# A change to a kernel

A Trainium2 kernel in raw Bass. Each change is traced through the code before it is run; then its result is given, and at the end why.

## The inputs

From the reference program:

~~~python
D_MODEL = 1024
BATCH = 1
SEQ = 256
DEPTH = 2
HEAD_DIM = 64
N_HEADS = 4
MIX_WIDTH = N_HEADS * HEAD_DIM
N_BRANCH = 4
NORM_EPS = 1e-6
MASK_VALUE = -1e30
SB_QBLOCK = 128
RWKV_DECAY_LORA = 64
RWKV_AAA_LORA = 64
RWKV_MV_LORA = 32
RWKV_GATE_LORA = 128
RWKV_GN_EPS = 64e-5
MOBA_BLOCK = 256
MOBA_TOPK = 3
MOBA_QCHUNK = 32
ROPE_THETA = 500000.0
ROPE_DIM = HEAD_DIM // 4
HGRN_CHUNK = 16
D_FF = -(-(8 * D_MODEL) // (3 * 256)) * 256
SB_COLS = 3 * MIX_WIDTH
RWKV_COLS = 3 * MIX_WIDTH + RWKV_DECAY_LORA + RWKV_AAA_LORA + RWKV_GATE_LORA
MOBA_COLS = 3 * MIX_WIDTH
HGRN_COLS = 4 * MIX_WIDTH
SB_OFF = 0
RWKV_OFF = SB_OFF + SB_COLS
MOBA_OFF = RWKV_OFF + RWKV_COLS
HGRN_OFF = MOBA_OFF + MOBA_COLS
GATE_OFF = HGRN_OFF + HGRN_COLS
IN_COLS = GATE_OFF + N_BRANCH * D_MODEL
DEPTH_2 = 1
GRID_W = 64
CTX_LEN = 256
MLA_HEADS = 8
QK_NOPE = 128
QK_ROPE = 64
V_DIM = 128
Q_LORA = 384
KV_LORA = 256
ROPE_BASE = 10000.0
ROPE_PAIRS = QK_ROPE // 4
Q_BLOCK = 128
ML_HEADS = 4
def setup_inputs(seed=0):
    out = dict(first_inputs(seed))
    for name, value in second_inputs(seed + 1).items():
        if name != "x":
            out[name + "_2"] = value
    return out
def setup_inputs(seed=0):
    import zlib
    import numpy as np
    out = dict(_drawn_inputs(seed))
    spreads = {}
    factors = {'rwkv_k_k': 5.491,
     'rwkv_gn_w': 5.96,
     'rwkv_gn_b': 6.034,
     'rwkv_v0': 5.82,
     'hgrn_gn_g': 6.109,
     'final_g': 2.674,
     'ctx_2': 3.308,
     'b_mod_2': 3.99,
     'norm1_2': 8.0,
     'q_norm_2': 8.0,
     'w_uq_2': 3.894,
     'kv_norm_2': 8.0,
     'conv_b_2': 8.0,
     'ml_norm_2': 8.0,
     'ml_skip_2': 8.0,
     'norm2_2': 8.0,
     'final_norm_2': 2.803}
    for name, (base, spread) in spreads.items():
        noise = np.random.default_rng([zlib.crc32(name.encode()), seed]).standard_normal(out[name].shape)
        drawn = base * np.exp(spread * noise) if base else spread * noise
        out[name] = jnp.asarray(drawn.astype(out[name].dtype))
    for name, factor in factors.items():
        out[name] = (out[name] * factor).astype(out[name].dtype)
    return out
~~~

## The kernel

This version passes the check below. Parts that the changes do not touch are left out, as marked.

~~~python
from contextlib import ExitStack
import numpy as np
import concourse.bass as bass
from concourse import mybir
ALU = mybir.AluOpType
ACT = mybir.ActivationFunctionType
F32 = mybir.dt.float32
I32 = mybir.dt.int32
U32 = mybir.dt.uint32
AX = mybir.AxisListType.X
L = 2
DFF = 2816
# ... lines 13 to 24 left out
def constants():
    p = np.arange(128)[:, None]
    f = np.arange(128)[None, :]
    one = lambda c: np.asarray(c, np.float32) * np.ones((128, 128), np.float32)
    parts = {}
    parts["ident"] = one(p == f)
# ... lines 31 to 33 left out
    parts["rmask"] = np.concatenate([lt, le, lt, le], 1)
# ... lines 35 to 53 left out
    ch = np.arange(128) % 64
# ... lines 55 to 103 left out
CST_GROUPS = [["ident", "ones", "misc", "ge", "rmask"],
# ... lines 105 to 121 left out
class Line:
# ... lines 123 to 133 left out
    def wait_ge(self, *names):
        for name in names:
            if name is None or (not self.final and name not in self.table):
                continue
            self.wait_at(*self.table[name])
    def wait_at(self, sem, value):
        if self.seen.get(sem.name, 0) < value:
# ... lines 141 to 188 left out
    def wait_ge(self, sem, value):
        return Counted()
    def matmul(self, *a, **k):
        return Counted()
    def one(self, *a, **k):
        return Counted()
# ... lines 195 to 199 left out
def mix(mixers, fill, plan, rest=True):
    mixers, n = list(mixers), 0
    while mixers or (fill and rest):
        for gx in list(mixers) or [None]:
# ... lines 204 to 206 left out
            for _ in range(plan[min(n, len(plan) - 1)] if mixers else 1):
# ... lines 208 to 212 left out
def build(nc, a, outs, coff, ooff, ocols):
    with ExitStack() as ctx:
# ... lines 215 to 226 left out
        low = ctx.enter_context(nc.sbuf_tensor("low", [128, LOW], F32))
# ... lines 228 to 230 left out
        banks = [ctx.enter_context(nc.psum_tensor(f"ps{i}", [128, 512], F32)) for i in range(8)]
# ... lines 232 to 266 left out
        def c(name, i=None, w=128):
            g, o, n = coff[name]
            if i is None:
                return cst[g][:, o:o + n]
            return cst[g][:, o + i * w:o + (i + 1) * w]
# ... lines 272 to 274 left out
        flat = lambda z: z.rearrange("p a b -> p (a b)")
# ... lines 276 to 306 left out
        ys = [alloc(2, 256) for _ in range(3)]
# ... lines 308 to 330 left out
        mm_ = flat(R.M4)
# ... lines 332 to 348 left out
        R.D = flat(R.rp)[:, 0:1024].rearrange("p (a n) -> p a n", a=8)
        R.DT = flat(R.rp)[:, 1024:2048].rearrange("p (a n) -> p a n", a=8)
        R.X = flat(R.ene).rearrange("p (a n) -> p a n", a=8)
        R.S = alloc(2, 2, 64)
# ... lines 353 to 357 left out
        gx = [B.gates] + [alloc(8, 256) for _ in range(2)]
# ... lines 359 to 372 left out
        M.rq = flat(M.P)[:, 0:1024].rearrange("p (a n) -> p a n", a=4)
# ... lines 374 to 379 left out
        F.buf = [ralloc(2, 2048) for _ in range(3)]
# ... lines 381 to 387 left out
        sc2, gain_x, gain_c, z_col, mod_half = (alloc(8) for _ in range(5))
# ... lines 389 to 400 left out
        T.R, T.rs1, T.qrs, T.krs = T.sgz[:, 3, :], T.sgz[:, 4, :], T.sgz[:, 0, :], flat(T.sgz[:, 1:3, :])
# ... lines 402 to 407 left out
        T.buf = [ralloc_low(2, 2048) for _ in range(3)]
# ... lines 409 to 420 left out
        T.P = [alloc(2, 512) for _ in range(3)]
        T.qr = [T.P[0][:, i, :] for i in range(2)]
        T.kr = T.P[1][:, 0, 0:256]
        T.PT = [alloc(4, 256) for _ in range(3)]
# ... lines 425 to 452 left out
        E.h2t = halves(flat(E.h2))
        E.xs = alloc(8, 128)
        E.sq = flat(E.xs).rearrange("p (a n) -> p a n", a=4)
# ... lines 456 to 467 left out
        crow = flat(cc)
        top16 = flat(E.hid)
# ... lines 470 to 473 left out
        E.SGT = flat(E.bi).rearrange("p (a n) -> p a n", a=4)
        E.hT = flat(E.hid).rearrange("p (a n) -> p a n", a=8)
        E.y = [flat(E.hid) for _ in range(3)] + [flat(E.h2)[:, 0:1024]]
        E.g2b, E.fb = flat(E.SG), flat(E.Sm)
        E.ot = halves(flat(x))
        table, slot_of, bank_of = {}, {}, {}
        ps = lambda name: banks[bank_of.get(name, 0)][:, :]
        wslot = lambda name: slots[slot_of.get(name, 0)]
# ... lines 482 to 526 left out
        def sync_program(S):
            turn = {"n": 0}
            held, landed = {}, {}
            def load(name, *pieces, at=None):
# ... lines 531 to 534 left out
                S.wait_ge(held.get(i))
                for view, src in pieces:
                    S.e.dma_start(view(slots[i]), src).then_inc(s_slot[i], 16)
                    landed[i] = landed.get(i, 0) + 16
# ... lines 539 to 543 left out
            def units(l, c0, w, n):
                columns(f"{l}w{c0}", a["w_in"][l], 8, c0, w)
                for _ in range(n):
# ... lines 547 to 557 left out
                load(f"{l}b{n}", (lambda t: t[:, 0:2048], a["w_branch"][l, n]))
            def none(n):
                for _ in range(n):
                    yield
            S.e.dma_start(col[:, :], a["cols"]).then_inc(s_first, 16)
            S.e.dma_start(flat(x), a["x"]).then_inc(s_first, 16)
            for l in range(L):
                for c0, w in RP_LOADS:
                    columns(f"{l}w{c0}", a["w_in"][l], 8, c0, w)
                    if l == 0 and c0 == RP_LOADS[0][0]:
                        S.e.dma_start(cst0[:, :], a["cst0"]).then_inc(s_cst0, 16)
                if l == 0:
                    S.e.dma_start(early, a["early"]).then_inc(s_par, 16)
                    S.e.dma_start(late, a["late"]).then_inc(s_par, 16)
                    table["par"] = (s_par, 32)
                fill = [proj(l)] + [gate(l, n, ch) for n in (1, 0, 2, 3) for ch in range(2)]
                mix([none(RW_STEPS)], fill, RW_PLAN, False)
                branch(l, 1)
                mix([none(HG_STEPS), none(SB_STEPS), none(MO_STEPS)], fill, MX_PLAN)
                for n in (0, 2, 3):
                    branch(l, n)
                for half in range(2):
                    columns(f"{l}o{half}", a["w_out"][l], 8, 512 * half, 512)
                for m, j in enumerate(FJOBS):
                    if l == 0 and m % 2 and 2 < m < 27:
                        modulation_part((m - 3) // 2)
                    if j[0] == "f" and j[2] == 0:
                        load(fname(l, j), (lambda t: t, a["w_ffn_up"][l, j[1]]))
                    if j[0] == "d" and j[2] == 0:
                        half, kc = j[1]
                        nk = 8 if kc < 2 else 6
                        load(fname(l, j), (lambda t: t[:, 0:nk * 512],
                                           a["w_ffn_down"][l, half, :, 4096 * kc:4096 * kc + 512 * nk]))
            for nm, c0, w, N in IN2:
                for s0 in range(0, w, 512):
                    columns(f"t{nm}{s0}", a["w_in_2"], 8, c0 + s0, min(512, w - s0))
            for ch in range(2):
                columns(f"uq{ch}", a["w_uq_2"], 3, 768 * ch, 768)
            load("qkblk", (lambda t: t[:, 0:2048], a["qk_blocks"]))
            for ch in range(2):
                columns(f"ukv{ch}", a["w_ukv_2"], 2, 1024 * ch, 1024)
            for nm, c0, o in GATES2:
                columns(f"t{nm}{o}", a["w_in_2"], 8, c0 + o, 512)
            columns("to0", a["w_out_2"], 8, 0, 512)
            ring_ = [(turn["n"] + 1 + i) % NSLOT for i in range(NSLOT)]
            order = [5, 6, 7, 8] + ring_[:1] + [3, 4] + [9, 10] + ring_[1:]
            n = 0
            for g_ in range(4):
                for nm in ("gate", "up", "down"):
                    for k in range(8):
                        if n == 0:
                            S.wait_ge("cells.pe", "cells.v", "cells.a")
                        if n == 2:
                            columns("to1", a["w_out_2"], 8, 512, 512)
                        if n == 5:
                            S.wait_ge("yT7", "gates2.pe")
                        load(f"e{g_}{nm}{k}", (lambda t: t, a[f"w_e_{nm}_2"][g_, k]), at=order[n % len(order)])
                        n += 1
            for t in range(2):
                S.wait_ge(f"out{t}.v", f"out{t}.a")
                S.e.dma_start(outs[0, 128 * t:128 * t + 128, :], E.ot[:, t, :]).then_inc(s_out, 16)
            S.e.wait_ge(s_out, 32)
        def tensor_program(PE):
            turn = {"m": 0, "p": 0, "f": 0, "w": 0}
            pool = {"m": [0, 1, 2, 3, 4], "p": [5, 6, 7], "f": list(range(8)), "w": list(range(8))}
            freed = {}
            ident, ones = c("ident"), c("ones")
            def take_bank(i, made, release):
                PE.wait_ge(freed.get(i))
                bank_of[made] = i
                freed[i] = release
                return banks[i]
            def take(kind, made, release):
                which = pool[kind]
                turn[kind] += 1
                return take_bank(which[(turn[kind] - 1) % len(which)], made, release)
            def transposes(lst):
                for o, z in lst:
                    k = z.shape[0]
                    ins = PE.e.transpose(o, z, ident[0:k, 0:k])
# ... lines 638 to 643 stand in the diff
                PE.group(b[:, 0:N], [(ones, sq[:, i, :]) for i in range(n)]).then_inc(*PE(f"{name}.ss"))
            def units(l, nm, c0, w, parts):
                wt = halves(wslot(f"{l}w{c0}")[:, 0:8 * w], 8)
                PE.wait_ge(f"{l}w{c0}")
                o = 0
                for i, kind in enumerate(parts):
                    b = take("p", f"{l}{nm}{i}.ps", f"{l}{nm}{i}.out")
                    if kind == "c":
                        out = b[:, 0:256]
                        prs = [(wt[:, j, o:o + 128], B.h[:, j, :]) for j in range(8)]
                        o += 128
                    else:
                        t = int(kind)
                        out = b[:, 0:256]
                        prs = [(B.h[:, j, 128 * t:128 * t + 128], wt[:, j, o:o + 256]) for j in range(8)]
                        o += 256 if t == 1 else 0
                    PE.group(out, prs[0:4], end=False)
                    yield
                    PE.group(out, prs[4:8], first=False).then_inc(*PE(f"{l}{nm}{i}.ps"))
                    yield
                PE.mark(f"{l}w{c0}.used")
            def proj(l):
                for nm, c0, w, parts in IN1:
                    yield from units(l, nm, c0, w, parts)
            def gate(l, n, ch):
                yield from units(l, f"g{n}{ch}", gate_col(n, ch), 512, "cccc")
            def modulation():
                PE.wait_ge("cc")
                for g3 in range(3):
                    b = take_bank(5, f"mod{g3}.ps", f"mod{g3}.row")
                    for kq in range(4):
                        w = wslot(f"mod{g3}{kq}").rearrange("p (k j n) -> p k j n", k=2, j=4)
                        PE.wait_ge(f"mod{g3}{kq}")
                        for k in range(2):
                            for j in range(4):
                                ins = PE.e.matmul(b[32 * j:32 * j + 2, :], cc[:, 2 * kq + k, :], w[:, k, j, :],
                                                  start=kq == 0 and k == 0, stop=kq == 3 and k == 1)
                        ins.then_inc(*PE(f"mod{g3}{kq}.used"))
                        if kq == 3:
                            PE.mark(f"mod{g3}.ps")
                        yield
                    PE.wait_ge(f"mod{g3}.row")
                    b = take_bank(5, f"mod{g3}.t", f"mod{g3}.out")
                    transposes([(b[:, 128 * i:128 * i + 128], mrow[:, 128 * i:128 * i + 128])
                                for i in range(4)]).then_inc(*PE(f"mod{g3}.t"))
                    yield
            def rwkv(l):
                PE.wait_ge(f"{l}th", f"{l}th1")
                b = take("m", f"{l}lw.ps", f"{l}lw.out")
                for t in range(2):
                    ins = one(b[:, 256 * t:256 * t + 256], R.th[0:65, 128 * t:128 * t + 128], w2r[0:65, l, :])
                ins.then_inc(*PE(f"{l}lw.ps"))
                b = take("m", f"{l}av.ps", f"{l}av.out")
                for i in range(2):
                    ins = one(b[:, 256 * i:256 * i + 256], a2r[64:128, l, 128 * i:128 * i + 128], R.p[64:128, 6, :])
                ins.then_inc(*PE(f"{l}av.ps"))
                yield
                PE.wait_ge(f"{l}sg")
                b = take("m", f"{l}g.ps", f"{l}g")
                for i in range(2):
                    ins = one(b[:, 256 * i:256 * i + 256], g2r[:, l, 128 * i:128 * i + 128], R.sg)
                ins.then_inc(*PE(f"{l}g.ps"))
                yield
                if l:
                    PE.wait_ge(f"{l}p5")
                    b = take("m", f"{l}vv.ps", f"{l}vv")
                    PE.group(b[0:32, 0:256], [(v1r[:, i, :], R.v[:, i, :]) for i in range(2)]).then_inc(
                        *PE(f"{l}vv.ps"))
                    yield
                    PE.wait_ge(f"{l}vv")
                    b = take("m", f"{l}vg.ps", f"{l}vg")
                    for i in range(2):
                        ins = one(b[:, 256 * i:256 * i + 256], v2r[0:32, 128 * i:128 * i + 128], R.vv[0:32, :])
                    ins.then_inc(*PE(f"{l}vg.ps"))
                    yield
                PE.wait_ge(f"{l}kk2")
                b = take("m", f"{l}kn.ps", f"{l}kn")
                one(b[:, :], c("blk"), flat(R.t1)).then_inc(*PE(f"{l}kn.ps"))
                yield
                PE.wait_ge(f"{l}rk")
                b = take("m", f"{l}bo.ps", f"{l}bo")
                one(b[:, :], c("blk"), flat(R.t1)).then_inc(*PE(f"{l}bo.ps"))
# ... lines 726 to 745 left out
                for n, (hd, t) in enumerate(hc):
                    po, i = 64 * (hd % 2), hd // 2
                    b = take("m", f"{l}M{n}.ps", f"{l}M{n}")
                    for z in range(2):
                        ins = one(b[:, 256 * z:256 * z + 256], R.KB[po:po + 64, z, i, 128 * t:128 * t + 128],
                                  flat(R.AR[po:po + 64, i, t, :, :]))
# ... lines 752 to 829 left out
            def stick(l):
# ... lines 831 to 844 left out
                for pr in range(2):
# ... lines 846 to 852 left out
                    for hd in hds:
                        b, lk = bs[hd], K.lk[:, hd, :]
                        PE.e.matmul(b[:, 0:384], ge, lk, start=False, stop=False)
                        PE.e.matmul(b[:, 0:128], ident, c("negsb"), start=False, stop=False)
                        PE.e.matmul(b[:, 256:384], ident, c("negsb"), start=False, stop=False)
# ... lines 858 to 870 left out
            def moba(l):
# ... lines 872 to 879 left out
                for pr in range(2):
# ... lines 881 to 887 left out
                    for hd in hds:
                        PE.e.matmul(bs[hd][:, 0:128], ident, ng, start=False, stop=False)
                        PE.e.matmul(bs[hd][:, 256:384], ident, ng, start=False, stop=True).then_inc(*PE(f"{l}ms{hd}.ps"))
# ... lines 891 to 1011 left out
            for l in range(L):
# ... lines 1013 to 1037 left out
                for _ in range(2):
# ... lines 1039 to 1080 left out
            for m, part in PARTS:
                if m == "S":
                    sums("z1", fin_sq, 1, 256, "w")
                elif m == "M":
                    sums("fin", T.m1sq, 1, 256, "w")
                elif m == "Q":
# ... lines 1087 to 1110 left out
            for j in range(2):
                PE.wait_ge(f"qp{2 * j + 1}0")
                b = take("m", f"qr{j}.ps", f"qr{j}")
                one(b[:, :], c("arot"), flat(T.qpe[:, 2 * j:2 * j + 2, :])).then_inc(*PE(f"qr{j}.ps"))
# ... lines 1115 to 1174 left out
            def stats():
# ... lines 1176 to 1182 left out
                for _ in range(ST_LATE):
# ... lines 1184 to 1205 left out
                for y, nm, read in ((1, "bf", "lg"), (0, "bi", "gr")):
                    b = take_bank(7, f"{nm}.ps", read)
                    for d in range(2):
                        order = [0, 1, 2, 3] if d == 0 else V_ORDER
                        turned = ident if d == 0 else c("flip")
# ... lines 1211 to 1217 left out
                for d in range(2):
# ... lines 1219 to 1222 left out
                    for n, s_ in enumerate(srcs):
                        ins = one(b[:, 4 * n:4 * n + 4], s_, ident[32 * d:32 * d + 4, 32 * d:32 * d + 4])
# ... lines 1225 to 1228 left out
                one(b[:, 0:32], c("flip"), flat(T.XT[:, 1, :, :])).then_inc(*PE("gn.ps"))
# ... lines 1230 to 1241 left out
                one(b[:, 0:256], T.qk[:, i, :], T.xc[:, i, 256:512]).then_inc(*PE(f"tq{i}.ps"))
            for t in range(4):
                for hd in range(0, 4, 2):
                    b = take("m", f"v1{t}{hd}.ps", f"v1{t}{hd}")
                    for i in range(4):
                        PE.wait_ge(f"bd{2 * hd + i}")
                        ins = one(b[:, 128 * i:128 * i + 128],
                                  T.xm[:, 2 * hd + i, t // 2, 2 + 128 * (t % 2):130 + 128 * (t % 2)],
                                  T.BD[:, 2 * hd + i, :])
                    ins.then_inc(*PE(f"v1{t}{hd}.ps"))
            PE.mark("v1.pe")
            def cell(d, q):
                own, AE = 2 * q + d, T.AE[d, q]
                for hd in (q, q + 2):
                    PE.wait_ge("gn", f"tq{2 * hd + 1}", f"tq{2 * hd}")
                    b = take_bank(own, f"mb{d}{hd}.ps", f"mr{d}{hd}")
                    for t in range(2):
                        ins = one(b[:, 128 * t:128 * t + 128], stat(d, "M", t)[:, hd:hd + 1].to_broadcast([128, 128]),
                                  ident)
                    ins.then_inc(*PE(f"mb{d}{hd}.ps"))
                    if d == 0:
                        for s4 in range(0, 4, 2):
                            b_ = take_bank(4 + s4 // 2, f"sc{hd}{s4}.ps", f"sc{hd}{s4}")
                            for z in range(2):
                                ins = PE.group(b_[:, 256 * z:256 * z + 256],
                                               [(T.xc[:, 2 * hd + i, 128 * (s4 + z):128 * (s4 + z) + 128],
                                                 T.qT[:, 2 * hd + i, :]) for i in range(2)])
                            ins.then_inc(*PE(f"sc{hd}{s4}.ps"))
                    yield
                    yield
                    for t in range(2):
                        use = [0, 1] + ([2] if d == 0 and t == 0 else [2, 3] if (d == 0 or t == 0) else [3])
                        PE.wait_ge(f"ae{d}{hd}", "v1.all")
                        b = take_bank(own, f"ch{d}{hd}{t}.ps", f"ch{d}{hd}{t}")
                        PE.group(b[:, 0:257], [(AE[:, s4, 128 * t:128 * t + 128], T.v1[:, s4, hd, :])
                                               for s4 in use]).then_inc(*PE(f"ch{d}{hd}{t}.ps"))
                        yield
            mix([cell(d, q) for d, q in heads], fill, CE_PLAN, False)
            PE.mark("cells.pe")
            mix([iter(range(AHEAD))], fill, [1], False)
            for t in range(2):
                PE.wait_ge(f"hn{t}")
                for hh in range(2):
                    b = take("m", f"yt{t}{hh}.ps", f"yt{t}{hh}")
                    transposes([(b[:, 128 * i:128 * i + 128], T.hn[:, t, 512 * hh + 128 * i:512 * hh + 128 * i + 128])
                                for i in range(4)]).then_inc(*PE(f"yt{t}{hh}.ps"))
            mix([], fill, [1])
            PE.mark("gates2.pe")
            w = halves(wslot("to0")[:, 0:4096], 8)
            PE.wait_ge("to0")
            bs = [take_bank(i, f"tx{i}.ps", f"x2{i}") for i in range(4)]
            for k in range(8):
                PE.wait_ge(f"yT{k}")
                for i in range(4):
                    ins = PE.e.matmul(bs[i][:, 0:256], w[:, k, 128 * i:128 * i + 128], T.yT[:, k, :], start=k == 0,
                                      stop=k == 7)
                    if k == 7:
                        ins.then_inc(*PE(f"tx{i}.ps"))
            PE.mark("to0.used")
            w = halves(wslot("to1")[:, 0:4096], 8)
            PE.wait_ge("to1")
            bl = [take_bank(6 + t, f"lgt{t}.ps", f"logits{t}") for t in range(2)]
            def logits_of(i):
                PE.wait_ge(f"z{i}.x")
                for t in range(2):
                    ins = PE.e.matmul(bl[t][:, 0:16], E.h2[:, i, 128 * t:128 * t + 128], wrt[:, i, :], start=i == 0,
                                      stop=i == 7)
                    if i == 7:
                        ins.then_inc(*PE(f"lgt{t}.ps"))
            for i in range(4):
                b = take_bank(4 + i % 2, f"tx{4 + i}.ps", f"x2{4 + i}")
                PE.group(b[:, 0:256], [(w[:, k, 128 * i:128 * i + 128], T.yT[:, k, :]) for k in range(8)]).then_inc(
                    *PE(f"tx{4 + i}.ps"))
                if i == 3:
                    PE.mark("to1.used")
                logits_of(2 * i)
                logits_of(2 * i + 1)
            pool["m"], pool["p"] = [0, 1, 2, 3, 4], [5, 6, 7]
            b = take_bank(0, "tok.ss", "tok.sqrt")
            PE.wait_ge("sq7.x")
# ... lines 1322 to 1327 stand in the diff
            for hh in range(2):
                for t in range(2):
# ... lines 1330 to 1335 stand in the diff
            PE.wait_ge("bi0")
            one(bx[:, 0:128], ones[0:16, :], E.bi[0:16, 0, 0:128]).then_inc(*PE("bx0.ps"))
            PE.wait_ge("h211")
            def first_tokens(i):
                PE.wait_ge("Sm0")
                b = take_bank((2, 3, 6, 7)[i % 4], f"xs0{i}.ps", f"xs0{i}")
                gathered(b[:, 0:128], i, 0, 128).then_inc(*PE(f"xs0{i}.ps"))
            first_tokens(0)
            first_tokens(1)
            def slots_of_tokens():
                PE.wait_ge("bi1")
                one(bx[:, 128:512], ones[0:16, :], E.bi[0:16, 0, 128:512]).then_inc(*PE("bx.ps"))
                PE.wait_ge("bi2")
                one(by[:, :], ones[0:16, :], E.bi[0:16, 1, :]).then_inc(*PE("by.ps"))
            def tokens_of(g_, h):
                PE.wait_ge("Sm1")
                b = take_bank(h, f"xg{g_}{h}.ps", f"xg{g_}{h}")
                for i in range(4):
                    ins = gathered(b[:, 128 * i:128 * i + 128], 4 * h + i, 128 * g_, 128 * g_ + 128)
                ins.then_inc(*PE(f"xg{g_}{h}.ps"))
            def turned_weights(t):
                PE.wait_ge("SG")
                b = take_bank(4 + t, f"sgt{t}.ps", f"sgt{t}")
                transposes([(b[:, 128 * g_:128 * g_ + 128], E.SG[:, t, 128 * g_:128 * g_ + 128])
                            for g_ in range(4)]).then_inc(*PE(f"sgt{t}.ps"))
            def residual(t, hh):
                for i in range(4):
                    PE.e.matmul(banks[4 + 2 * t + hh][:, 128 * i:128 * i + 128], x[:, 4 * hh + i, 128 * t:128 * t + 128],
                                ident, start=False, stop=False)
            def row(name, bank, hh, column):
                b = take_bank(bank, f"{name}{hh}.ps", f"{name}{hh}")
                for i in range(4):
                    ins = one(b[:, 128 * i:128 * i + 128], column(4 * hh + i).to_broadcast([128, 128]), ident)
                ins.then_inc(*PE(f"{name}{hh}.ps"))
            between = {(0, "gate", i): (lambda i=i: first_tokens(i + 2)) for i in range(6)}
            between[0, "gate", 6] = slots_of_tokens
            for z in range(2):
                between[0, "up", 4 + z] = lambda z=z: turned_weights(z)
                between[0, "up", 6 + z] = lambda z=z: row("g2b", 6 + z, z, lambda i: mod[:, 40 + i, 0:1])
                for g_ in range(3):
                    between[g_, "down", z] = lambda g_=g_, z=z: tokens_of(g_ + 1, z)
                between[3, "down", z] = lambda z=z: row("fb", z, z, lambda i: pc("final_norm_2", i))
                for t in range(2):
                    between[1, "gate", 1 + 2 * t + z] = lambda t=t, z=z: residual(t, z)
            def stream(g_, nm, lhs, bs):
                for k in range(8):
                    w = wslot(f"e{g_}{nm}{k}").rearrange("p (e n) -> p e n", e=4)
                    PE.wait_ge(f"e{g_}{nm}{k}", f"xs0{k}" if (g_, nm) == (0, "gate") else None)
                    for ch in range(2):
                        for e_ in range(4):
                            ins = PE.e.matmul(bs[ch][32 * e_:32 * e_ + 32, :], lhs(k, e_),
                                              w[:, e_, 512 * ch:512 * ch + 512], start=k == 0, stop=k == 7)
                    ins.then_inc(*PE(f"e{g_}{nm}{k}.used"))
                    if (g_, nm, k) in between:
                        between[g_, nm, k]()
                    if g_ and nm == "gate" and k == 0:
                        combine(g_ - 1)
            def last_down(bs):
                for ch in range(2):
                    for n in range(4):
                        ld = f"e3down{4 * ch + n}"
                        w = wslot(ld).rearrange("p (k e n) -> p k e n", k=2, e=4)
                        PE.wait_ge(ld)
                        for z in range(2):
                            k = 2 * n + z
                            for e_ in range(4):
                                ins = PE.e.matmul(bs[ch][32 * e_:32 * e_ + 32, :], E.hT[:, k, 32 * e_:32 * e_ + 32],
                                                  w[:, z, e_, :], start=k == 0, stop=k == 7)
                        ins.then_inc(*PE(f"{ld}.used"))
                        if (3, "down", 4 * ch + n) in between:
# ... lines 1406 to 1411 stand in the diff
                    for t in range(2):
                        PE.wait_ge(f"y{g_}{ch}", "sgt0", "sgt1")
                        if g_ == 0:
                            take_bank(4 + 2 * t + ch, f"acc{t}{ch}.ps", f"os{t}{ch}")
                        ins = PE.e.matmul(banks[4 + 2 * t + ch][:, :], E.SGT[:, g_, 128 * t:128 * t + 128],
                                          E.y[g_][:, 512 * ch:512 * ch + 512], start=g_ == 0, stop=g_ == 3)
                        if g_ == 3:
                            ins.then_inc(*PE(f"acc{t}{ch}"))
            for g_ in range(4):
                mine = lambda k, e_: E.xs[:, k, 32 * e_:32 * e_ + 32]
                if g_:
                    PE.wait_ge(f"xg{g_}1")
                bs = [take_bank(ch, f"eg{g_}{ch}.ps", f"eg{g_}{ch}") for ch in range(2)]
                stream(g_, "gate", mine, bs)
                bs = [take_bank(2 + ch, f"eu{g_}{ch}.ps", f"eu{g_}{ch}") for ch in range(2)]
                stream(g_, "up", mine, bs)
                PE.wait_ge(f"eu{g_}1")
                for ch in range(2):
                    b = take_bank(ch, f"et{g_}{ch}.ps", f"et{g_}{ch}")
                    transposes([(b[:, 128 * i:128 * i + 128], E.hid[:, ch, 128 * i:128 * i + 128])
                                for i in range(4)]).then_inc(*PE(f"et{g_}{ch}.ps"))
                PE.wait_ge(f"et{g_}1")
                bs = [take_bank(2 + ch, f"ed{g_}{ch}.ps", f"y{g_}{ch}") for ch in range(2)]
                if g_ < 3:
                    stream(g_, "down", lambda k, e_: E.hT[:, k, 32 * e_:32 * e_ + 32], bs)
                else:
                    last_down(bs)
        def scalar_program(A):
            Exp, Ln, Copy, Tanh = ACT.Exp, ACT.Ln, ACT.Copy, ACT.Tanh
            def take_copy(out, z):
                return A.act(out, z, Copy)
            def squares(name, sq, src, D):
                A.act(sq, src, ACT.Square, scale=float(D) ** -0.5).then_inc(*A(f"{name}.sq"))
            def inverse_root(name, rs, eps=misc(1)):
                A.wait_ge(f"{name}.ss")
                A.act(rs, ps(f"{name}.ss")[:, 0:rs.shape[1]], Ln, bias=eps).then_inc(*A(f"{name}.ln"))
                A.act(rs, rs, Exp, scale=-0.5).then_inc(*A(f"{name}.rs"))
            def evict(l, nm, i, out, f=Copy, scale=1.0, bias=None, name=None):
                A.wait_ge(f"{l}{nm}{i}.ps")
                A.act(out, ps(f"{l}{nm}{i}.ps")[:, 0:256], f, scale=scale, bias=bias).then_inc(
                    *A(name or f"{l}{nm}{i}.out"))
            def input_unit(l, nm, i):
                if nm == "hq":
                    if i < 2:
                        evict(l, nm, i, B.hq[:, i, :])
                    else:
                        evict(l, nm, i, B.hf[:, i - 2, :], Exp, scale=-1.0)
                if nm == "hg":
                    if i < 2:
                        evict(l, nm, i, B.hi[:, i, :])
                    else:
                        evict(l, nm, i, B.hg[:, i - 2, :], Tanh, scale=0.5, name=f"{l}{nm}{i}.th")
                if nm == "sq":
                    evict(l, nm, i, B.sqk[:, i, :], scale=0.125 if i < 2 else 1.0)
                if nm == "sv":
                    evict(l, nm, i, B.sv[:, i, :])
                if nm == "mq":
                    evict(l, nm, i, B.mqk[:, i, :], scale=0.125 if i < 2 else 1.0)
                if nm == "mv":
                    evict(l, nm, i, B.mv[:, i, :])
            def late(n, done):
                for i in range(n):
                    yield
                    if i:
                        done(i - 1)
                    yield
                done(n - 1)
            def proj(l):
                for nm, c0, w, parts in IN1:
                    yield from late(len(parts), lambda i, nm=nm: input_unit(l, nm, i))
            def gate(l, n, ch):
                buf = B.mg if n == 1 else gx[max(n - 1, 0)]
                yield from late(4, lambda i: evict(l, f"g{n}{ch}", i, buf[:, 4 * ch + i, :], Tanh, scale=0.5))
            def none(n):
                for _ in range(n):
                    yield
            def modulation():
                for g3 in range(3):
                    yield from none(3)
                    A.wait_ge(f"mod{g3}.ps", "mrow")
# ... lines 1492 to 1615 left out
            def ffn(l):
                mods = modulation()
                for m in range(len(FJOBS)):
                    if m + 2 < len(FJOBS):
                        split(l, m + 2)
                    elif l == 1:
# ... lines 1622 to 1635 left out
            for l in range(L):
# ... lines 1637 to 1652 left out
                if l == 1:
                    A.e.dma_start(flat(T.ctxT), a["ctx"]).then_inc(s_ctx, 16)
# ... lines 1655 to 1860 left out
            for ch in range(2):
                for t in range(2):
                    A.wait_ge(f"acc{t}{ch}")
                    A.act(flat(E.xs)[:, 512 * ch:512 * ch + 512], banks[4 + 2 * t + ch][:, :], ACT.Square,
# ... lines 1865 to 1870 left out
        def vector_program(V):
# ... lines 1872 to 1890 left out
            def none(n):
                for _ in range(n):
# ... lines 1893 to 1912 left out
            def by_head(z):
                return flat(z).rearrange("p (g d) -> p g d", d=64)
# ... lines 1915 to 1926 left out
            def rwkv(l):
# ... lines 1928 to 1973 left out
                for n in range(8):
                    V.wait_ge(f"{l}M{n}.ps")
                    V.tt(R.M4[:, n, :], ps(f"{l}M{n}.ps")[:, :], c("rmask"), mul).then_inc(*V(f"{l}M{n}"))
# ... lines 1977 to 1983 left out
                V.tt(R.D, R.D, bc8(c("ident")), add).then_inc(*V())
                V.tt(R.DT, R.M4[:, :, 0:128], bc8(c("levt", 0)), mul).then_inc(*V())
                V.tt(R.DT, R.DT, bc8(c("ident")), add).then_inc(*V(f"{l}D00", f"{l}D01"))
# ... lines 1987 to 2022 left out
                variances(f"{l}y", R.y, True, halves(flat(R.Lm[:, 0:4, :])), R.st)
# ... lines 2024 to 2078 left out
            def hgrn(l):
                idb = c("ident").unsqueeze(1).to_broadcast([128, 4, 128])
# ... lines 2081 to 2096 left out
                for lev in range(1, 8):
                    m = 1 << (lev - 1)
                    part = lambda z, half: flat(z).rearrange("p (b k m) -> p b k m", k=2, m=m)[:, :, half, :]
# ... lines 2100 to 2187 left out
            def ffn(l):
# ... lines 2189 to 2208 left out
                for m, j in enumerate(FJOBS):
# ... lines 2210 to 2213 left out
                    elif l == 1:
# ... lines 2215 to 2450 left out
            def cell(d, q):
                AE, dn = T.AE[d, q], T.dn[d, q]
                for hd in (q, q + 2):
# ... lines 2454 to 2456 left out
                    mk = c("rmask", 1) if d == 0 else c("ge")
# ... lines 2458 to 2554 left out
            for g_ in range(4):
# ... lines 2556 to 2561 left out
                for ch in range(2):
# ... lines 2563 to 2565 left out
                    if g_ == 3:
                        V.wait_ge("fb1")
                        o = slice(512 * ch, 512 * ch + 512)
                        for t in range(2):
# ... lines 2570 to 2572 left out
                            V.tt(E.ot[:, t, o], banks[4 + 2 * t + ch][:, :], E.fb[:, o], mul).then_inc(*V())
# ... lines 2574 to 2578 left out
            V.stt(E.ot[:, 1, 512:1024], banks[7][:, :], E.sr[:, 1, 0:1], E.fb[:, 512:1024], mul, mul).then_inc(*V("out1.v"))
# ... lines 2580 to 2612 left out
        def _(e):
            start("sp", e, s_out, sync_program)
        @block.scalar
        def _(e):
            start("a", e, s_a, scalar_program)
        @block.vector
        def _(e):
            start("v", e, s_v, vector_program)
        @block.gpsimd
        def _(e):
            start("g", e, s_g, pool_program)
        @block.tensor
        def _(e):
# ... lines 2626 to 2735 left out
~~~

## The check

Each version is built for the chip and then run in the instruction-level simulator with its race detector on. The run must end, and the outputs must be finite and agree with the reference within bounds. A version can fail by a data race, a semaphore race, a deadlock, NaN or inf, wrong values, a read of memory that it has not written, or a refusal by the build. The simulator fills memory that was never written with NaN and refuses most reads of bytes that still belong to an earlier tile.

## Change 1, to the kernel above

~~~diff
--- before.py
+++ after.py
@@ -638,6 +638,10 @@
                 return ins
             def one(out, l, r):
                 return PE.e.matmul(out, l, r, start=True, stop=True)
+            def keep_busy(i, n):
+                PE.wait_ge(freed.get(i))
+                for _ in range(n):
+                    one(banks[i][:, 0:256], ident, flat(x)[:, 0:256])
             def sums(name, sq, n, N, kind="m"):
                 PE.wait_ge(f"{name}.fold" if n == 1 else f"{name}.sq")
                 b = take(kind, f"{name}.ss", f"{name}.ln")
@@ -1322,6 +1326,7 @@
             for t in range(2):
                 ins = one(b[:, t:t + 1], E.sq[:, 0, 128 * t:128 * t + 128], ones[:, 0:1])
             ins.then_inc(*PE("tok.ss"))
+            keep_busy(5, 5)
             PE.wait_ge("aff")
             b = take_bank(7, "at.ps", "at")
             transposes([(b[0:16, 128 * t:128 * t + 128], E.aff[:, t, :]) for t in range(2)]).then_inc(*PE("at.ps"))
@@ -1330,6 +1335,7 @@
                     b = take_bank(2 * t + hh, f"h2{t}{hh}.ps", f"h2{t}{hh}")
                     transposes([(b[:, 128 * i:128 * i + 128], E.h2[:, 4 * hh + i, 128 * t:128 * t + 128])
                                 for i in range(4)]).then_inc(*PE(f"h2{t}{hh}.ps"))
+            keep_busy(5, 6)
             def gathered(out, i, lo, hi_):
                 return PE.group(out, [(E.h2t[:, t, 128 * i:128 * i + 128], E.Sm[:, t, lo:hi_]) for t in range(2)])
             bx, by = take_bank(4, "bx.ps", "Sm1"), take_bank(5, "by.ps", "SG")
@@ -1406,6 +1412,8 @@
                             between[3, "down", 4 * ch + n]()
                         if ch and n == 1:
                             combine(3, (0,))
+                        elif 3 <= 4 * ch + n < 7:
+                            keep_busy(0, 4)
                 combine(3, (1,))
             def combine(g_, halves_=(0, 1)):
                 for ch in halves_:
~~~

### Trace

1. Hunks.
   - Hunk 1 adds `keep_busy(i, n)`: a wait on `freed.get(i)`, then n `one` matmuls of `ident` with `flat(x)[:, 0:256]` into `banks[i][:, 0:256]`. It takes no bank and increments nothing.
   - Hunk 2 calls `keep_busy(5, 5)` after `tok.ss`.
   - Hunk 3 calls `keep_busy(5, 6)` after the `h2` transposes.
   - Hunk 4 adds `keep_busy(0, 4)` in `last_down` as an `elif` behind `if ch and n == 1`, for 3 <= 4*ch+n < 7.

2. Operand legality. `ident` is a [128,128] fp32 stationary operand in SBUF. `flat(x)[:, 0:256]` is a moving operand of 256 columns. The output is 256 fp32 values, 1024 bytes, half of one 2 KiB bank. All start at partition 0, so the operands are legal.

3. Does hunk 2 overwrite live data in bank 5? The `tx{4+i}` loop takes banks 4,5,4,5, so at i=3 bank 5 holds `tx7.ps` with release `x27`. After that come `tok.ss` in bank 0 and the logits in banks 6 and 7. `keep_busy(5, 5)` waits on `x27`, the release that the next taker of bank 5 would need. The reader is therefore finished.

4. Is `x[:, 0, :]` written by then? `flat(x)[:, 0:256]` is exactly `x[:, 0, :]`. Taking bank 0 for `tok.ss` waits on `x20`, the release of `tx0.ps`, and `logits_of` has waited for every `z{i}.x`. Apart from its first load by DMA, the lines that write x up to here are left out. The printed `residual` reads the same bytes later, so they still hold x here.

5. Hunk 3: the h2 takes use banks 0, 1, 2 and 3. Bank 5 still has `x27` as its release. `by = take_bank(5, "by.ps", "SG")` follows, and its matmul is issued on the same engine with `start=True` over 512 columns. Matmuls complete in program order on TensorE, so `by` overwrites the filler before `by.ps` fires. `bx` is in bank 4 and is untouched.

6. Hunk 4, which trips run it:
   - ch=0: indices 0, 1, 2 are excluded; 3 runs.
   - ch=1: index 4 (n=0) runs; index 5 (n=1) takes the `combine(3, (0,))` arm; index 6 (n=2) runs; index 7 does not.
   So the calls come at 3, 4 and 6, with `combine(3, (0,))` between the second and third.

7. Is bank 0 free? `between[3, "down", 0]` calls `row("fb", 0, 0, ...)`, which takes bank 0 with release `fb0`; index 1 takes bank 1. From index 3 on, `freed[0]` is `fb0`, so the copy of that row out of PSUM has been made. `last_down` accumulates in banks 2 and 3, and `combine` in 4 to 7. No accumulation group in bank 0 has its bits cleared. The PSUM side closes.

8. The SBUF read at these trips: does anything else own `flat(x)[:, 0:256]` by now? The setup has `E.ot = halves(flat(x))`. x is eight chunks of 256, 2048 columns; the output DMA reads `E.ot[:, t, :]` as a row of 1024. Thus `E.ot[:, 0, 0:512]` is `flat(x)[:, 0:512]` and covers all 256 filler columns.

9. Who writes it, and when? With `g_ == 3`, ch=0, the vector engine waits on `fb1`, sets `o` to 0:512 and, at t=0, runs `V.tt(E.ot[:, t, o], banks[4 + 2 * t + ch][:, :], E.fb[:, o], mul)`. That reads bank 4, whose final sum is signalled by `acc00`. `combine(3, (0,))` at index 5 issues it: `if g_ == 3: ins.then_inc(*PE(f"acc{t}{ch}"))`. The lines just before the `tt` are left out, but a correct read of bank 4 needs at least `acc00`.

10. Indices 3 and 4: these reads precede the `acc00` matmul in TensorE order, and matmuls complete in that order. A vector write behind `acc00` comes after them, so these two calls are ordered.

11. Index 6: TensorE waits for `e3down6`, a weight load, then runs the real matmuls, then waits on `fb0`, already met, and reads `flat(x)[:, 0:256]`. Neither wait comes from the vector's `E.ot` write. `acc00` was raised one load earlier, so the vector can be writing `E.ot[:, 0, 0:512]` before, during or after the read. In the other direction, the vector's write would need a TensorE increment issued after the index 6 filler; the filler has none, and the ch=0 vector work comes before its ch=1 work.

12. Could the ring close it? The load `e3down6` waits on the release of its slot by earlier TensorE use, not on `out0.v`. Before the change TensorE's last reads of x were in `residual`, during `g_ == 1`, so the reuse was safe.

13. Effect on values: the filler result in bank 0 is never read, so outputs would stay right and nothing hangs. What remains is an unordered read and write of the same 256 columns in SBUF, which the race detector reports. The expected first failure is a data race at index 6 between the TensorE read of x and the vector write of `E.ot`; the hidden lines before the `tt` are the only reservation.

Verdict before the run: it fails with a data race (chance of passing: 7 in 100).

### Result

The version failed with a data race.

~~~text
RaceCondition: Single-core race (core 0)
READ(low) without proper synchronization with prior op WRITE(low) which is DVE instruction #1205, but this READ is only synchronized with DVE instructions through #1204.
Prior Instruction I-5395 : DVE TensorTensor wait:S[s_v_results]>=1204 out=[dt.float32@low_set:[[15456, 128], [1, 512]]] in=[dt.float32@ps4_set:[[512, 128], [1, 512]], dt.float32@high_set+1024:[[27776, 128], [1, 512]]] op=AluOpType.mult  update:S[s_v_results]++1
Current Instruction I-13755 :  PE Matmult out=[dt.float32@ps0_set:[[512, 128], [1, 256]]] in=[dt.float32@low_set:[[15456, 128], [1, 256]], dt.float32@cst0_set:[[928, 128], [1, 128]]] start_tensor_calc=True stop_tensor_calc=True tile_size=(128, 128) tile_position=(0, 0) 
~~~

## Trying a fix

Step 11 found it: the Matmult into ps0 is the index 6 filler of `keep_busy(0, 4)`; DVE #1205 is the `E.ot` `tt` from ps4. TensorE knows DVE only through #1204. That filler needs an operand nothing rewrites; waiting for DVE would stall `last_down`.

~~~diff
--- before.py
+++ after.py
@@ -639,8 +639,8 @@
             def one(out, l, r):
                 return PE.e.matmul(out, l, r, start=True, stop=True)
-            def keep_busy(i, n):
+            def keep_busy(i, n, z=flat(x)[:, 0:256]):
                 PE.wait_ge(freed.get(i))
                 for _ in range(n):
-                    one(banks[i][:, 0:256], ident, flat(x)[:, 0:256])
+                    one(banks[i][:, 0:256], ident, z)
             def sums(name, sq, n, N, kind="m"):
                 PE.wait_ge(f"{name}.fold" if n == 1 else f"{name}.sq")
@@ -1414,5 +1414,5 @@
                             combine(3, (0,))
                         elif 3 <= 4 * ch + n < 7:
-                            keep_busy(0, 4)
+                            keep_busy(0, 4, flat(E.hid)[:, 768:1024])
                 combine(3, (1,))
             def combine(g_, halves_=(0, 1)):
~~~

Columns 768:1024 of `flat(E.hid)` are chunks 6 and 7 of `E.hT`. Index 3 has already read them as weights, and index 7 reads them again, so they stay unchanged at 3, 4 and 6. The earlier calls keep x, which `residual` still needs. No count or space changes. The remaining risk is a second race in bank 0, though its release `fb0` is waited for. Chance of passing: 93 in 100.

The patched version passed the check.

The run confirms that moving the `last_down` filler off `flat(x)` removes the race and shows no second one; the patched version was not run on a chip. The patch cures the fault with no added wait. It gives up nothing of the change: all three calls and their counts stay. That the filler in the message is the one at index 6 rests partly on the left-out lines before the `tt`.

## Why change 1 failed

The deciding rule, from the message and the code, is that a read overlapping another engine's write needs a wait in one direction. Before the change, TensorE's last printed reads of x were in `residual`, ahead of the matmuls that raise `acc00`, so the vector engine's wait for the final sum also ordered its write to `E.ot` after them. A filler issued behind `acc00` loses that protection.

On a chip the filler might read mixed bytes, but its product goes to bank 0, which nothing takes or reads after `fb0`. The vector write is unaffected, so only the checker objects (not run).

The trace in hindsight. The forecast was right. Step 11 decided it, after step 8 set `E.ot` over `flat(x)` and step 6 listed the calls at 3, 4 and 6. Recounted: 8 chunks of 256 give 2048 columns, each `E.ot` row is 1024, and the written 0:512 covers the 256 read. Step 9 rested partly on the left-out lines before the `tt`, and step 4 on left-out writers of x. The result settles the reservation in step 13: the checker found no order between the read and the write. The patched version passed with x still read by the two earlier calls, which agrees with steps 3 to 5.

To carry over. When dummy matmuls are added late in a kernel, check every alias of the operand they read for a writer on another engine or by DMA, and find the wait between them, even if the dummy result is discarded.
